# A change to a kernel

A Trainium2 kernel in Tile. Each change is traced through the code before it is run; then its result is given, and at the end why.

## The inputs

From the reference program:

~~~python
D_MODEL = 1024
BATCH = 1
SEQ = 1024
DEPTH = 1
N_MIXERS = 4
N_HEADS = 16
HEAD_DIM = D_MODEL // N_HEADS
BLOCK_Q = 128
CHUNK = 128
GMLP_GROUPS = 8
GMLP_DIM = D_MODEL
LORA_W = 64
LORA_A = 64
LORA_G = 128
N_EXPERTS = 16
N_GROUPS = 4
EXPERTS_PER_GROUP = N_EXPERTS // N_GROUPS
TOP_K = 2
D_EXPERT = 512
ALPHA = (2 * DEPTH) ** 0.25
BETA = (8 * DEPTH) ** -0.25
LN_EPS = 1e-5
GN_EPS = 64e-5
kernel_name = "hybrid_fox_gmlp_stickbreak_rwkv7_grouped_moe"
~~~

The reference program's inputs, by name, type and shape:

~~~text
x: float32 [1, 1024, 1024]
ln1_g: float32 [1, 1024]
ln1_b: float32 [1, 1024]
ln2_g: float32 [1, 1024]
ln2_b: float32 [1, 1024]
fox_w_in: float32 [1, 1024, 4112]
fox_b_f: float32 [1, 16]
fox_w_out: float32 [1, 1024, 1024]
gm_w_in: float32 [0, 1024, 2048]
gm_b_in: float32 [0, 2048]
gm_ln_g: float32 [0, 1024]
gm_ln_b: float32 [0, 1024]
gm_w_s: float32 [0, 8, 128, 128]
gm_b_s: float32 [0, 8, 128]
gm_w_out: float32 [0, 1024, 1024]
sb_w_in: float32 [0, 1024, 3072]
sb_w_out: float32 [0, 1024, 1024]
rw_mu: float32 [0, 6, 1024]
rw_w_rkv: float32 [0, 3, 1024, 1024]
rw_w0: float32 [0, 1024]
rw_w1: float32 [0, 1024, 64]
rw_w2: float32 [0, 64, 1024]
rw_a0: float32 [0, 1024]
rw_a1: float32 [0, 1024, 64]
rw_a2: float32 [0, 64, 1024]
rw_g1: float32 [0, 1024, 128]
rw_g2: float32 [0, 128, 1024]
rw_k_k: float32 [0, 1024]
rw_k_a: float32 [0, 1024]
rw_r_k: float32 [0, 16, 64]
rw_gn_g: float32 [0, 1024]
rw_gn_b: float32 [0, 1024]
rw_w_out: float32 [0, 1024, 1024]
router_w: float32 [1024, 16]
router_b: float32 [16]
moe_w_gate: float32 [1, 16, 1024, 512]
moe_w_up: float32 [1, 16, 1024, 512]
moe_w_down: float32 [1, 16, 512, 1024]
~~~

## The kernel

This version passes the check below. Parts that the changes do not touch are left out, as marked.

~~~python
import math
from contextlib import ExitStack
import numpy as np
import concourse.bass as bass
import concourse.bacc as bacc
import concourse.tile as tile
from concourse import mybir
from concourse.bass_utils import run_bass_kernel_spmd
F32 = mybir.dt.float32
F16 = mybir.dt.float16
BF16 = mybir.dt.bfloat16
I32 = mybir.dt.int32
AF = mybir.ActivationFunctionType
OP = mybir.AluOpType
AX = mybir.AxisListType.X
PSUM = bass.MemoryType.PSUM
DRAM = bass.MemoryType.DRAM
S, D, H, HD = 1024, 1024, 16, 64
NT, KT, NP = S // 128, D // 128, H // 2
E, DE, NG, EG = 16, 512, 4, 4
FT = DE // 128
ALPHA = 2.0 ** 0.25
EPS = 1e-5
WS = 64.0
RWS = 1.0 / WS
PS = 16384.0
VW = 2 * HD + 2
CW = (16.0, 2.0 ** -4, 2.0 ** -12)
BIG = 1e30
CAP = 160
CH = 128
NA, CA, TA = 1, 80, 5
GS = 1024.0
QG = 2
EARLY = ((12, 5), (13, 6))
FETCH = (0,0,1,2,3,5,7,7)
LASTF = 7
NORM = {3:(((0,"vv"),),),4:(((1,"av"),),((2,"av"),),),6:(((4,"av"),),),7:(((3,"vm"),),((5,"av"),),),9:(((7,"ap"),),),11:(((6,"av"),),)}
LASTN = "av,vv".split(",")
ORDER_AT = (5, 7)
PEX = False
NCJ = -(-(S - CAP) // CH)
REG = CAP + NCJ * CH
SLOTS = 2 * S + NA * CA
MAXCH = max(min((SLOTS - k * (CAP + 1)) // CH, k * (NCJ - 1)) + k for k in range(1, E + 1) if k * (CAP + 1) <= SLOTS)
NAMES = ["x", "ln1_g", "ln1_b", "ln2_g", "ln2_b", "fox_w_in", "fox_b_f", "fox_w_out",
         "router_w", "router_b", "moe_w_gate", "moe_w_up", "moe_w_down"]
def dram_ap(t, offset, ap):
    return bass.AP(tensor=t.tensor, offset=t.offset + offset, ap=ap)
class Kern:
    def __init__(self, tc, I, out):
        self.tc, self.nc, self.I, self.out = tc, tc.nc, I, out
        self.fill_q = []
    def split(self, h, l, src, scale, he):
        nc = self.nc
        if he == "act":
            nc.scalar.activation(h, src, AF.Copy, scale=scale)
        else:
            nc.gpsimd.tensor_scalar(h, src, scale, 1.0, op0=OP.mult, op1=OP.mult)
        nc.vector.scalar_tensor_tensor(l, src, scale, h, op0=OP.mult, op1=OP.subtract)
    def tr(self, out, in_):
        n = in_.shape[0]
        self.nc.tensor.transpose(out, in_, self.identf[:n, :n])
    def fill(self, us):
        done = 0
        while us > done and self.fill_q:
            at = next((n for n, u in enumerate(self.fill_q) if len(u) < 3 or u[2] in self.turned[NP - 1]), None)
            if at is None:
                break
            c, f = self.fill_q.pop(at)[:2]
            f()
            done += c
        return done
    def flush(self):
        self.fill(1e9)
    def mm3(self, p, ah, al, bh, bl, first, last):
        nc = self.nc
        nc.tensor.matmul(p, ah, bh, start=first, stop=False)
        nc.tensor.matmul(p, ah, bl, start=False, stop=False)
        return nc.tensor.matmul(p, al, bh, start=False, stop=last)
    def consts(self, pool, tmp):
        nc = self.nc
        jp = tmp.tile([128, 128], I32, name="jp")
        nc.gpsimd.iota(jp, pattern=[[1, 128]], base=0, channel_multiplier=-1)
        self.identf = pool.tile([128, 128], F32, name="identf")
        nc.vector.tensor_scalar(self.identf, jp, 0.0, None, op0=OP.is_equal)
        self.identh = pool.tile([128, 128], F16, name="identh")
        nc.vector.tensor_copy(self.identh, self.identf)
        self.before = pool.tile([128, 128], BF16, name="before")
        nc.vector.tensor_scalar(self.before, jp, 0.0, None, op0=OP.is_gt)
        self.ones = pool.tile([128, 128], BF16, name="ones")
        nc.vector.memset(self.ones, 1.0)
    def front(self, pv, ps):
# ... lines 94 to 97 left out
        def load_x(t):
            xr[t] = pv.tile([128, D], F32, name="xr", bufs=3)
            nc.sync.dma_start(xr[t], x[t * 128:(t + 1) * 128, :])
        wv0, wv1 = ((pv.tile([128, KT, 512], F16, name=f"wvh{i}"), pv.tile([128, KT, 512], F16, name=f"wvl{i}"))
                    for i in range(2))
        def load_wv(half, wv, he):
            for k, m in ((0,1),(1,1),(2,1),(3,1),(4,2),(6,2)) if half == 0 else ((0, 2), (2, 2), (4, 2), (6, 2)):
                r = pv.tile([128, 2, 512], F32, name="wvr", bufs=4)[:, :m, :]
                ks = slice(k, k + m)
                nc.sync.dma_start(r, w_k[:, ks, 2048 + half * 512:2048 + (half + 1) * 512])
                self.split(wv[0][:, ks, :], wv[1][:, ks, :], r, WS, he)
        def transp_x(t):
            ts = slice(t * 128, (t + 1) * 128)
            if t >= 2:
                hl = pv.tile([128, 2, D], F16, name="xhl", bufs=2)
# ... lines 113 to 117 left out
            for c in range(2):
                p = ps.tile([128, 4, 128], F32, name="xp", bufs=2)
# ... lines 120 to 131 left out
        wfr = pv.tile([128, KT, H], F32, name="wfr")
        nc.sync.dma_start(wfr, w_k[:, :, 3072:3072 + H])
        bfb = pv.tile([128, H], F32, name="bfb")
        nc.sync.dma_start(bfb, dram_ap(I["fox_b_f"], 0, [[0, 128], [1, H]]))
        wfh = pv.tile([128, KT, H], F16, name="wfh")
        wfl = pv.tile([128, KT, H], F16, name="wfl")
        self.split(wfh, wfl, wfr, WS, "pool")
        pf = ps.tile([128, NT, H], F32, name="pf")
# ... lines 140 to 159 left out
        def sm(name):
            return pv.tile([128, NT, H], F32, name=name)
# ... lines 162 to 178 left out
        pc = ps.tile([H, 2, 512], F32, name="pc")
        for t in range(NT):
            self.tr(pc[:, t // 4, (t % 4) * 128:(t % 4 + 1) * 128], lf[:, t, :])
        lfT = pv.tile([H, S], F32, name="lfT")
        nc.vector.tensor_copy(lfT, pc.rearrange("p a b -> p (a b)"))
        zeros = pv.tile([H, 1], F32, name="zeros")
        nc.gpsimd.memset(zeros, 0.0)
        cT = pv.tile([H, S], F32, name="cT")
        nc.vector.tensor_tensor_scan(cT, lfT, zeros.to_broadcast([H, S]), 0.0, op0=OP.add, op1=OP.add)
        cp = pv.tile([H, 3, S], F16, name="cp")
        r1, r2 = (pv.tile([H, S], F32, name=f"cr{n}", tag="xr", bufs=3) for n in range(2))
# ... lines 190 to 195 left out
        zt = pv.tile([128, D], F32, name="zt")
        nc.gpsimd.memset(zt, 0.0)
        nc.sync.dma_start(self.acc[S:, :], zt)
    def v_units(self, t, half, wv):
# ... lines 200 to 202 left out
        def unit(k):
            if k == 0:
                st["p"] = self.psj.tile([128, 512], F32, name="pj", bufs=2)
# ... lines 206 to 216 left out
    QKG = [(0, 0), (1, 1024), (2, 3088)]
    def load_w(self, hp, step=None):
        nc = self.nc
        at = 0
        for n, off in self.QKG:
            h = self.wp.tile([128, KT, 128], F16, name="wh", bufs=3)
            l = self.wp.tile([128, KT, 128], F16, name="wl", bufs=3)
            self.W[hp, n] = (h, l)
            for c in range(2):
                def load(n=n, off=off, c=c):
                    r = self.wp.tile([128, 4, 128], F32, name="wr", bufs=3)
                    ks = slice(4 * c, 4 * c + 4)
                    nc.sync.dma_start(r, self.w_k[:, ks, off + hp * 128:off + (hp + 1) * 128])
                    return self.W[hp, n][0][:, ks, :], self.W[hp, n][1][:, ks, :], r
                if step is None:
                    self.split(*load(), WS, "pool")
                else:
                    self.load_split(load, step + (0, 2, 6, 8, 11, 13)[at])
                at += 1
    def load_split(self, load, step):
        def late(tiles):
            with self.tc.issue_after(self.mn.ins), self.tc.issue_after(self.gated.ins):
                self.split(*tiles, WS, "pool")
        self.later.append((step - 4, lambda: self.later.append((step, lambda t=load(): late(t)))))
    def load_c(self, hp):
        for j in range(2):
            o = (1 - j) * 64
            c = self.c_d[2 * hp + j]
            self.nc.sync.dma_start(self.QB[hp % 2][o + 3:o + 6, j, :], c)
            self.nc.sync.dma_start(self.KX[hp % 2][o:o + 3, 2 * j + 1, :], c)
    def bias_rows(self):
        nc, wk = self.nc, self.wk
        w = wk.tile([3, 2, S], F16, name="cw", tag="s", bufs=3)
        for n, sign in enumerate((1.0, -1.0)):
            nc.gpsimd.memset(w[:, n, :], sign * CW[0])
            for m in (1, 2):
                nc.gpsimd.affine_select(w[:, n, :], w[:, n, :], pattern=[[0, S]], compare_op=OP.is_gt,
                                        fill=sign * CW[m], base=m, channel_multiplier=-1)
        self.QB = [wk.tile([128, 2, S], F16, name=f"qb{n}") for n in range(2)]
        self.KX = [wk.tile([128, 4, S], F16, name=f"kx{n}") for n in range(2)]
        for q, k in zip(self.QB, self.KX):
            for j in range(2):
                o = (1 - j) * 64
                nc.gpsimd.memset(q[o:o + 64, j, :], 0.0)
                nc.vector.memset(k[o:o + 64, 2 * j + 1, :], 0.0)
                nc.sync.dma_start(q[o:o + 3, j, :], w[:, 0, :])
                nc.sync.dma_start(k[o + 3:o + 6, 2 * j + 1, :], w[:, 1, :])
        self.identb = wk.tile([128, 128], BF16, name="identb")
        nc.vector.tensor_copy(self.identb, self.identf)
        self.mask = wk.tile([128, 128], BF16, name="mask")
        nc.vector.tensor_scalar(self.mask, self.before, BIG, None, op0=OP.mult)
    def proj_units(self, hp):
        nc, wk = self.nc, self.wk
        st = {}
        def unit(n, c, k):
            h, l = self.W[hp, n]
            cs = slice(c * 512, (c + 1) * 512)
            if k == 0:
                st["p"] = self.psj.tile([128, 512], F32, name="pj", bufs=2)
            p = st["p"]
            if n < 2:
                self.mm3(p, h[:, k, :], l[:, k, :], self.xTh[:, k, cs], self.xTl[:, k, cs],
                         k == 0, k == KT - 1)
            else:
                t = k // 2
                ts = slice(c * 512 + t * 128, c * 512 + (t + 1) * 128)
                for kk in range(k % 2 * 4, k % 2 * 4 + 4):
                    self.mm3(p[:, t * 128:(t + 1) * 128], self.xTh[:, kk, ts], self.xTl[:, kk, ts],
                             h[:, kk, :], l[:, kk, :], kk == 0, kk == KT - 1)
            if k < KT - 1:
                return
            with self.tc.high_priority():
                evac(n, c, p, cs)
        def evac(n, c, p, cs):
            if n == 2:
                sg = self.SG[hp, c] = wk.tile([128, 512], F32, name="sg", bufs=3)
                nc.scalar.activation(sg, p, AF.Tanh, scale=0.5 * RWS)
                nc.gpsimd.tensor_scalar(sg, sg, 0.5, 0.5, op0=OP.mult, op1=OP.add)
                return
            if n == 0 and c == 0:
                self.QA[hp] = wk.tile([128, 2, S], F16, name="qa", bufs=2)
            sc = -RWS * HD ** -0.5 if n == 0 else RWS
            for j in range(2):
                a, o = (slice(h * 64, (h + 1) * 64) for h in (j, 1 - j))
                if n == 0:
                    hi = self.QA[hp][a, j, cs]
                    nc.scalar.activation(hi, p[a], AF.Copy, scale=sc)
                    nc.vector.scalar_tensor_tensor(self.QB[hp % 2][a, j, cs], p[a], sc, hi, op0=OP.mult, op1=OP.subtract)
                    nc.scalar.activation(self.QA[hp][o, j, cs], p[a], AF.Copy, scale=sc)
                else:
                    hi = self.KX[hp % 2][a, 2 * j:2 * j + 2, cs]
                    nc.scalar.activation(hi, p[a, None, :].to_broadcast([64, 2, 512]), AF.Copy, scale=sc)
                    nc.vector.scalar_tensor_tensor(self.KX[hp % 2][o, 2 * j, cs], p[a], sc, hi[:, 0, :], op0=OP.mult,
                                                   op1=OP.subtract)
        return [(0.66, lambda n=n, c=c, k=k: unit(n, c, k)) for n in range(3) for c in range(2)
                for k in range(KT)]
    def attn_s(self, hp, i, j, ps):
        nc, wk = self.nc, self.wk
        n = (i + 1) * 128
        qb = slice(i * 128, (i + 1) * 128)
        sp = ps.tile([128, S], F32, name="sp", bufs=2)
        for c in range((n + 511) // 512):
            ks = slice(512 * c, min(n, 512 * (c + 1)))
            nc.tensor.matmul(sp[:, ks], self.QA[hp][:, j, qb], self.KX[hp % 2][:, 2 * j, ks], start=True, stop=False)
            nc.tensor.matmul(sp[:, ks], self.QB[hp % 2][:, j, qb], self.KX[hp % 2][:, 2 * j + 1, ks], start=False,
                             stop=ks.stop < n)
        nc.tensor.matmul(sp[:, n - 128:n], self.identb, self.mask, start=False, stop=True)
        mn = wk.tile([128, 1], F32, name="mn", bufs=4)
        self.mn = nc.vector.tensor_reduce(mn, sp[:, :n], axis=AX, op=OP.min)
        s = wk.tile([128, S], F32, name="s", bufs=3)
        nc.scalar.activation(s[:, :n], sp[:, :n], AF.Exp, scale=-1.0, bias=mn)
        hl = wk.tile([128, 2 * S], F16, name="hl", bufs=3)[:, :2 * n]
        nc.scalar.activation(hl[:, :n], s[:, :n], AF.Copy, scale=PS)
        nc.vector.scalar_tensor_tensor(hl[:, n:], s[:, :n], PS, hl[:, :n], op0=OP.mult, op1=OP.subtract)
        pT = wk.tile([128, 2 * NT, 128], F16, name="pT", bufs=5)[:, :2 * (i + 1), :]
        nc.sync.dma_start_transpose(pT, hl)
        return pT
    def attn_o(self, hp, i, j, pT, ps):
        nc, wk = self.nc, self.wk
        hd = 2 * hp + j
        nb = QG if hp < NP - 1 else 1
        if i % nb == 0 and j == 0:
            self.o_ps = ps.tile([128, QG, 2, HD + 1], F32, name="ops", bufs=2)
        V = self.V[hd // 8]
        vo = hd % 8 * VW
        vh, vl = slice(vo, vo + HD + 1), slice(vo + HD + 2, vo + VW)
        o = self.o_ps[:, i % nb, j, :]
        for b in range(i + 1):
            nc.tensor.matmul(o, pT[:, b, :], V[b][:, vh], start=(b == 0), stop=False)
            nc.tensor.matmul(o[:, :HD], pT[:, b, :], V[b][:, vl], start=False, stop=False)
            nc.tensor.matmul(o, pT[:, i + 1 + b, :], V[b][:, vh], start=False, stop=(b == i))
        if j == 0 or i % nb < nb - 1:
            return
        T = self.o_ps[:, :nb]
        r = wk.tile([128, QG, 2, 1], F32, name="ro", bufs=2)[:, :nb]
        nc.vector.reciprocal(r, T[:, :, :, HD:])
        x = wk.tile([128, QG, 2, HD], F32, name="ox", bufs=1)[:, :nb]
        nc.vector.tensor_tensor(x, T[:, :, :, :HD], r.to_broadcast([128, nb, 2, HD]), op=OP.mult)
        sg = self.SG[hp, i // 4].rearrange("p (a b c) -> p a b c", b=2, c=HD)[:, (i + 1 - nb) % 4:i % 4 + 1]
        self.gated = nc.gpsimd.tensor_tensor(x, x, sg, op=OP.mult)
        gh, gl = (wk.tile([128, QG, 2, HD], F16, name=f"g{n}", bufs=2)[:, :nb] for n in "hl")
        nc.scalar.activation(gh, x, AF.Copy)
        nc.gpsimd.tensor_tensor(gl, x, gh, op=OP.subtract)
        ts = slice((i + 1 - nb) * 128, (i + 1) * 128)
        def turn():
            for g, oT in ((gh, self.oTh), (gl, self.oTl)):
                nc.sync.dma_start_transpose(oT[:, hp, ts].rearrange("p (a b) -> p a b", b=128),
                                            g.rearrange("p a b c -> p (a b c)"))
            self.turned[hp].add(i)
        self.later.append((self.now + 2, turn))
    def pairs(self, ps):
        LA = 4
        self.bias_rows()
        self.later = []
        todo = [(hp, i, j) for hp in range(NP) for i in ((0,1,6,7,2,3,4,5) if hp < NP - 1 else range(NT)) for j in range(2)]
        per = len(todo) // NP
        self.load_c(0)
        self.fill_q += self.proj_units(0)
        self.load_w(1)
        gates = 2 * KT
        step = (3 * gates * 0.66 + 0.195 * sum(range(1, NT + 1)) * 2) / per
        due = step
        ready = {}
        def start(n):
            if n < len(todo):
                hp = todo[n][0]
                if n % per == 0:
                    while len(self.fill_q) > gates:
                        self.fill(0.1)
                    if hp + 1 < NP:
                        self.load_c(hp + 1)
                        if hp + 2 < NP:
                            self.load_w(hp + 2, n - LA + 11)
                        self.fill_q += self.proj_units(hp + 1)
                ready[n] = self.attn_s(*todo[n], ps)
        for n in range(LA):
            start(n)
        for n, (hp, i, j) in enumerate(todo):
            if n == per * (NP - 1):
                self.flush()
                self.wp_guard.__exit__(None, None, None)
                self.mid_begin()
                for t in range(4):
                    self.fill_q += [u + (t,) if k == KT - 1 else u for k, u in enumerate(self.out_units(t, 0))]
                step, due = 2.3, 0
            start(n + LA)
            if n >= per * (NP - 1):
                due += step - 0.085 * (i + 1) - (0.11 * (todo[n + LA][1] + 1) if n + LA < len(todo) else 0)
                due -= self.fill(due)
            elif n + LA < len(todo):
                due += step - 0.085 * (i + 1) - 0.11 * (todo[n + LA][1] + 1)
                due -= self.fill(due)
            self.now = n
            for at in sorted(self.later, key=lambda t: t[0]):
                if at[0] <= n or n > per * (NP - 1):
                    self.later.remove(at)
                    at[1]()
            self.attn_o(hp, i, j, ready.pop(n), ps)
            if hp in (4, 5) and n % 4 == 0:
                self.load_wo0((n - 4 * per) // 4)
        while self.later:
            self.later.pop(0)[1]()
        self.flush()
    def mid_begin(self):
        tc, nc, I = self.tc, self.nc, self.I
        p2 = self.p2 = self.st.enter_context(tc.tile_pool(name="p2", bufs=1, side="left", reuse_waits="tile"))
        w1 = self.big.tile([128, 2, KT, 512], F16, name="wo1", tag="xTh")
        self.wo[1] = (w1[:, 0], w1[:, 1])
        for k in range(0, KT, 2):
            r = self.wk.tile([128, 2, 512], F32, name="wor", tag="qa", bufs=2)
            nc.sync.dma_start(r, self.wo_k[:, k:k + 2, 512:])
            self.split(w1[:, 0, k:k + 2, :], w1[:, 1, k:k + 2, :], r, WS, "act" if k % 4 else "pool")
        ring = self.big.tile([128, 4, D], F32, name="ring", tag="xTl")
        self.RES = {t: ring[:, t, :] for t in range(4)}
        self.XA = {}
        self.gb = [p2.tile([128, D], F32, name=f"gb{i}") for i in range(2)]
        for t, n in zip(self.gb, ("ln1_g", "ln1_b")):
            nc.sync.dma_start(t, dram_ap(I[n], 0, [[0, 128], [1, D]]))
        self.rw = p2.tile([128, KT, E], F32, name="rw", tag="xh", bufs=2)
        nc.sync.dma_start(self.rw, I["router_w"].rearrange("(k p) e -> p k e", p=128))
        self.rwh, self.rwl = (p2.tile([128, KT, E], F16, name=n) for n in ("rwh", "rwl"))
        self.split(self.rwh, self.rwl, self.rw, WS, "pool")
        self.rb = p2.tile([128, E], F32, name="rb")
        nc.sync.dma_start(self.rb, dram_ap(I["router_b"], 0, [[0, 128], [1, E]]))
        def io(name, n, pattern, base, cm=0, dt=F32):
            t = p2.tile([128, n], dt, name=name)
            nc.gpsimd.iota(t, pattern=pattern, base=base, channel_multiplier=cm,
                           allow_small_or_imprecise_dtypes=True)
            return t
        self.wdesc = io("wdesc", E, [[-1, E]], E)
        self.wasc = io("wasc", E, [[1, E]], 1)
        self.tokid = io("tokid", NT, [[128, NT]], 0, 1, F16)
        self.place = io("place", CAP, [[1, CAP]], 0, 0, F16)
        self.spare = io("spare", 1, [[0, 1]], S, 1)
        self.tg = p2.tile([128, NT, 2, 4], F16, name="tg")
        nc.gpsimd.memset(self.tg[:, :, :, 1], 1.0)
        nc.gpsimd.tensor_copy(self.tg[:, :, :, 0], self.tokid[:, :, None].to_broadcast([128, NT, 2]))
        self.oh = p2.tile([128, NT, 2, E], BF16, name="ohs")
        self.rank = p2.tile([128, NT, 2], F32, name="rank")
        self.asum = None
        self.LA, self.LG, self.idx, self.dst, self.gate, self.HH = {}, {}, {}, {}, {}, {}
    def load_wo0(self, k):
        nc = self.nc
        if k == 0:
            w0 = self.big.tile([128, 2, KT, 512], F16, name="wo0", tag="v0")
            self.wo[0] = (w0[:, 0], w0[:, 1])
        def load():
            r = self.wp.tile([128, 512], F32, name="wr", bufs=3)
            nc.sync.dma_start(r, self.wo_k[:, k, :512])
            return self.wo[0][0][:, k, :], self.wo[0][1][:, k, :], r
        self.load_split(load, self.now + 4)
    def out_units(self, t, c):
# ... lines 469 to 471 left out
        def unit(k):
            if k == 0:
                self.OP[t, c] = self.psj.tile([128, 512], F32, name="pj", bufs=2)
# ... lines 475 to 477 left out
            if k == KT - 1:
                xa = self.p2.tile([128, 512], F32, name="xh", bufs=2)
# ... lines 480 to 491 left out
    def ln(self, res, eps, cut):
        nc, pool, (g, b) = self.nc, self.p2, self.gb
        st = pool.tile([128, 2, 6], F32, name="bst", bufs=2)
        for c in range(2):
            nc.vector.bn_stats(st[:, c, :], res[:, c * 512:(c + 1) * 512])
        mv = pool.tile([128, 2], F32, name="mv", bufs=2)
        nc.vector.bn_aggr(mv, st)
        mean = mv[:, 0:1]
        v, vh, y, a = (pool.tile([128, 1], F32, name=n, bufs=2) for n in ("lv", "lvh", "ly", "la"))
# ... lines 501 to 504 left out
        for _ in range(3):
# ... lines 506 to 509 left out
    def norm1(self, t):
        nc = self.nc
        res = self.RES[t]
        cut = [slice(0, D // 2), slice(D // 2, D)] if t >= 7 else [slice(0, D)]
        self.ln(res, EPS * WS * WS, cut)
        ts = slice(t * 128, (t + 1) * 128)
        hl = self.hl = self.p2.tile([128, 2, D], F16, name="hlr", bufs=1)
        for c in cut:
            nc.scalar.activation(hl[:, 0, c], res[:, c], AF.Copy)
            nc.vector.tensor_tensor(hl[:, 1, c], res[:, c], hl[:, 0, c], op=OP.subtract)
        (nc.scalar if t >= 6 else nc.sync).dma_start(self.hl_d[ts, :], hl.rearrange("p a d -> p (a d)"))
    def logits(self, t, tiles):
        nc, ps = self.nc, self.psr
        if t == tiles[0]:
            self.PR = ps.tile([128, 2 * len(tiles) + 12, E], F32, name="pr", bufs=1)
        hT = self.p2b.tile([128, 2 * KT, 128], F16, name="hT", bufs=1)
# ... lines 526 to 529 left out
        else:
            for c in range(2):
                p = ps.tile([128, 2, KT // 2, 128], F16, name="tp", bufs=2)
# ... lines 533 to 539 left out
    def route(self, tiles):
        nc, p2, ps = self.nc, self.p2b, self.psr
        nt, t0 = len(tiles), tiles[0]
        lg, rk = self.PR[:, :nt], self.PR[:, nt:2 * nt]
        def sm(name, shape=(E,), dt=F32):
            return p2.tile([128, nt] + list(shape), dt, name=name, bufs=1)
        def bt(c):
            return c[:, None, :].to_broadcast([128, nt, c.shape[-1]])
        V = nc.vector
# ... lines 549 to 569 left out
        def v4(a):
            return a.rearrange("p t (a b) -> p t a b", b=EG)
        def f4(a):
            return a.rearrange("p t a b -> p t (a b)")
        def bc(a):
            return a[:, :, :, None].to_broadcast([128, nt, NG, EG])
# ... lines 576 to 591 left out
        ns = self.p2.tile([128, E], F32, name="asums")
        self.asum = self.p2.tile([128, E], BF16, name="asum", bufs=2)
# ... lines 594 to 608 left out
        for q in (0, 1, 2) if prev is None else (2,0,1):
# ... lines 610 to 615 left out
            if prev is None:
                self.LA[q] = p2.tile([128, E], F32, name=f"la{q}")
                V.tensor_copy(self.LA[q][:m, :ne], ll)
            else:
                self.idx[o] = p2.tile([128, E], I32, name=f"idx{q}")
                self.indexed = V.tensor_tensor(self.idx[o][:m, :ne], ll, self.LA[q][:m, :ne], op=OP.add)
        if prev is None:
            self.idxa = p2.tile([128, NA], I32, name="idxa")
# ... lines 624 to 634 left out
        og = p2.tile([128, nt, 2, 3, E], F16, name="og", tag="pd")
# ... lines 636 to 638 left out
        for q in (0, 1, 2) if prev is None else (2,0,1):
# ... lines 640 to 645 left out
            if prev is None:
                self.LG[q] = p2.tile([128, 3, E], F32, name=f"lg{q}")
# ... lines 648 to 653 left out
    def targets(self, key, m, ne, idx, lg):
        nc, p2 = self.nc, self.p2b
        dst = self.dst[key] = p2.tile([128, ne], I32, name=f"dst{key}")
        gate = self.gate[key] = p2.tile([128, ne], F32, name=f"gate{key}")
        e = p2.tile([128, E], F32, name="dste", bufs=2)[:m, :ne]
        nc.vector.tensor_scalar(e, lg[:m, 0, :ne], 0.0, self.spare[:m, :], op0=OP.is_equal, op1=OP.mult)
        nc.vector.tensor_tensor(dst[:m, :], e, idx[:m, :ne], op=OP.add)
        nc.vector.tensor_tensor(gate[:m, :], lg[:m, 1, :ne], lg[:m, 2, :ne], op=OP.add)
        nc.vector.tensor_scalar(gate[:m, :], gate[:m, :], RWS / GS, None, op0=OP.mult)
    def pad(self):
        nc, p2 = self.nc, self.p2
        tot = self.psr.tile([128, E], F32, name="tot", tag="pr", bufs=1)
        nc.tensor.matmul(tot, self.ones, self.asum, start=True, stop=True)
        d, m = (self.p2b.tile([128, NA], F32, name=n) for n in ("padd", "padm"))
        nc.vector.tensor_scalar(d, tot[:, :NA], -1.0, float(CA), op0=OP.mult, op1=OP.add)
        nc.vector.tensor_scalar(m, d, 0.0, self.identf[:, 0:1], op0=OP.max, op1=OP.mult)
        ns = p2.tile([128, E], BF16, name="asum", bufs=2)
        nc.vector.tensor_copy(ns, self.asum)
        nc.vector.tensor_tensor(ns[:, :NA], self.asum[:, :NA], m, op=OP.add)
        self.asum = ns
    def load_chunk(self, n):
# ... lines 675 to 683 left out
        h = pool.tile(shape, F16, name=f"mh{kind}{sfx}")
        l = pool.tile(shape, F16, name=f"ml{kind}{sfx}")
        nk = 1024 // shape[2]
        for c in range(shape[1] // nk):
            if n == 3 * NA:
                if c % 2 == 0:
                    both = self.p3b.tile([128, 2, nk, shape[2]], F32, name="raww", tag=("mh2b", "ml2b")[c // 2])
                r = both[:, c % 2]
            else:
                r = self.p3a.tile([128, nk, shape[2]], F32, name="raw", tag="raw", bufs=5)
# ... lines 694 to 703 left out
    JOBS = [(e, 0, CA) for e in range(NA)] + [(e, CA, CAP - CA) for e in range(NA)] + [(e, 0, CAP) for e in range(NA, E)]
    @staticmethod
    def parts(job):
        e, o, n = job
        return [(o + a, min(128, n - a)) for a in range(0, n, 128)]
    LISTS = [(0, 128, E), (128, CAP - 128, E), (CA, CAP - CA, NA)]
    def gather_first(self, xg):
# ... lines 711 to 713 left out
        xT = self.XT[job] = self.p2b.tile([128, 2 * KT, n], F16, name="xT0")
# ... lines 715 to 717 left out
        for c in range(0, 2 * KT, 8):
            p = self.psr.tile([128, 8, n], F16, name="xq", tag="tp", bufs=2)
# ... lines 720 to 722 left out
    def gather(self, job):
        nc = self.nc
        e, jo, jn = job
        xT = self.p3b.tile([128, 2 * KT, CAP], F16, name="xT", bufs=2)[:, :, :jn]
        for q, (o, n) in enumerate(self.parts(job)):
            xg = self.p3b.tile([128, 2 * D], F16, name=f"xg{q}", bufs=2)
# ... lines 729 to 734 left out
            for c in range(8 if n > 64 and e >= NA else 0, 2 * KT, 8):
                p = self.psr.tile([128, 8, n], F16, name="xq", tag="tp", bufs=2)
# ... lines 737 to 740 left out
    def up_mm(self, gu, job, f):
        e, jo, n = job
        gh, gl = self.MW[3 * e]
        uh, ul = self.MW[3 * e + 1]
        xT = self.XT[job]
        fs = slice(f * 128, (f + 1) * 128)
        for q, (wh, wl) in enumerate(((gh, gl), (uh, ul))):
            for k in range(KT):
                self.mm3(gu[:, q, :], wh[:, k, fs], wl[:, k, fs], xT[:, k, :], xT[:, KT + k, :],
                         k == 0, k == KT - 1)
    def up(self, job, f, ps):
        nc, p3b = self.nc, self.p3b
        e, jo, n = job
        if f == 0:
            self.HH[job] = p3b.tile([128, FT, 2, n], F16, name="hh", bufs=2)
        hh, hl = self.HH[job][:, :, 0, :], self.HH[job][:, :, 1, :]
        fs = slice(f * 128, (f + 1) * 128)
        gu = ps.tile([128, 2, n], F32, name="gu", bufs=3)
        with self.tc.issue_after(self.exp_in.ins) if e < NA and jo == 0 and f >= 2 else ExitStack():
            self.up_mm(gu, job, f)
        t = p3b.tile([128, n], F32, name="t", bufs=2)
        a = p3b.tile([128, n], F32, name="a", bufs=2)
# ... lines 763 to 767 left out
    def down(self, job, ps):
# ... lines 769 to 776 left out
        if big:
            (o, n), = big
            mb = slice(o - jo, o - jo + n)
            p = ps.tile([128, 2, 512], F32, name="yp", bufs=1)
        first = job in self.JOBS[:NA]
        for cc in ((0,), (1,)) if end or first else ((0, 1),):
# ... lines 783 to 791 left out
          if 1:
            if big and 1 in cc:
                if last:
                    self.last_rows(job, o, n, [p[:n, c, :] for c in range(2)])
                else:
                    yr = p3b.tile([128, D], F32, name="yr0", bufs=1)
# ... lines 798 to 806 left out
    def down_small(self, job, o, n):
# ... lines 808 to 813 left out
        yT = self.YT[job] = p3b.tile([128, KT, n], F32, name="yT", bufs=1)
        if n > 32:
            p = self.psr.tile([128, KT, n], F32, name="yp2", tag="pr", bufs=1)
# ... lines 817 to 821 left out
        else:
            p = self.psr.tile([128, KT, 2, n], F32, name="yp2", tag="pr", bufs=1)
# ... lines 824 to 829 left out
            yl = self.p2b.tile([128, KT, n], F32, name="yl", tag="pd", bufs=1)
            nc.scalar.activation(yl, p[:, :, 1, :], AF.Copy)
            nc.vector.tensor_tensor(yT, p[:, :, 0, :], yl, op=OP.add)
    def key(self, job, o):
        return "a" if job in self.JOBS[:NA] else o
    def part_gate(self, job, o, n):
        return self.gate[self.key(job, o)][:n, job[0]:job[0] + 1]
    def add_rows(self, job, o, n, yr):
        self.nc.gpsimd.indirect_dma_start(
            out=self.acc, out_offset=bass.IndirectOffsetOnAxis(ap=self.dst[self.key(job, o)][:n, job[0]:job[0] + 1], axis=0),
            in_=yr[:n, :], in_offset=None, compute_op=OP.add)
    def rows(self, job):
        nc, p3b, ps = self.nc, self.p3b, self.psr
        for o, n in self.parts(job):
# ... lines 844 to 846 left out
            yr = None if job == self.JOBS[-1] else p3b.tile([64, D], F32, name="yr1", bufs=1)
            pq = []
            for c in range(2):
                p = ps.tile([64, 512], F32, name="yq", tag="tp", bufs=2)
# ... lines 851 to 860 left out
    def slots(self):
        nc, p3, ps = self.nc, self.p2, self.psr
        def sm(name, shape, dt=F32):
            return p3.tile([128] + shape, dt, name=name, bufs=1)
        tot = ps.tile([128, E], F32, name="tot", tag="pr", bufs=1)
# ... lines 866 to 875 left out
        exc = p3.tile([128, E, NCJ], F32, name="exc", tag="lim", bufs=1)
        nc.vector.tensor_tensor(exc, inc, val, op=OP.subtract)
        self.exc, self.val, self.inc, self.zero = exc, val, inc, zero
        add = sm("add", [E])
        nc.gpsimd.iota(add, pattern=[[REG, E]], base=0, channel_multiplier=0, allow_small_or_imprecise_dtypes=True)
        pr, su = self.p2b.tile([128, NT * 2, E], F32, name="prd", tag="pd", bufs=1), sm("sum", [NT * 2])
# ... lines 882 to 886 left out
    def chunks(self):
        nc, p2, po = self.nc, self.p2, self.p3b
        self.lst = self.p2b.tile([2, 128], I32, name="lst")
        pid = po.tile([128, 1], F32, name="pid")
        nc.gpsimd.iota(pid, pattern=[[0, 1]], base=0, channel_multiplier=1, allow_small_or_imprecise_dtypes=True)
        fld = po.tile([128, 2, E, NCJ], F32, name="fld")
# ... lines 893 to 896 left out
        eq, dump, lf = po.tile([128, E, NCJ], F32, name="eq"), po.tile([128, E, NCJ], F32, name="edump"), po.tile([128, 2], F32, name="lf")
# ... lines 898 to 901 left out
        pl = self.psr.tile([128, 2, 128], F32, name="pl", tag="tp", bufs=2)
        self.tr(pl[0:2, 0, :], lf)
        nc.vector.tensor_copy(self.lst, pl[0:2, 0, :])
        onesf, diag = po.tile([128, 128], F32, name="onesf"), po.tile([128, 128], F32, name="diag")
# ... lines 906 to 908 left out
        self.vsb = self.p2b.tile([128, 128], F32, name="vsb")
        nc.vector.tensor_copy(self.vsb, pl[:, 1, :])
        self.nch = self.p2b.tile([1, 1], I32, name="nch")
        nc.vector.tensor_copy(self.nch, self.inc[0:1, E - 1, NCJ - 1:NCJ])
    def order(self):
        nc, V, p2, po = self.nc, self.nc.vector, self.p2, self.p3b
        A, q, C = (po.tile([128, NT, E], d, name=n) for n, d in (("ordA", F32), ("ordq", F32), ("ordC", BF16)))
        x, pos = po.tile([128, NT], F32, name="ordx"), po.tile([128, NT], F32, name="ordp")
# ... lines 917 to 920 left out
        rk = self.psr.tile([128, NT + 1, E], F32, name="ordr", tag="tp", bufs=2)
# ... lines 922 to 925 left out
        rks, inc = po.tile([128, NT + 1, E], F32, name="ordt"), po.tile([128, E], F32, name="ordi")
# ... lines 927 to 933 left out
        viol, nz = po.tile([128, 1], F32, name="ordv"), po.tile([128, 1], F32, name="ordn")
# ... lines 935 to 938 left out
        self.again = self.p2b.tile([1, 1], I32, name="again")
        V.tensor_copy(self.again, viol[0:1, :])
        place = self.p2b.tile([128, S], F16, name="places", tag="ohr")
        nc.gpsimd.iota(place, pattern=[[1, S]], base=0, channel_multiplier=0, allow_small_or_imprecise_dtypes=True)
        self.R = []
        for pool, tag in ((p2, "hlr"), (self.p2b, "res"), (self.p2b, "hT")):
            r = pool.tile([128, 2, S], F16, name="ordR", tag=tag)
            self.R += [r[:, 0, :], r[:, 1, :]]
        self.R += [p2.tile([128, S], F16, name="ordR", tag="xh", bufs=2) for _ in range(2)]
        for n in range(NT):
            V.tensor_scalar(self.R[n], place, pos[:, n:n + 1], None, op0=OP.is_equal)
        here, late = po.tile([128, NT], F32, name="ordh"), po.tile([128, NT], F32, name="ordl")
# ... lines 951 to 953 left out
    def perm(self):
        nc, V = self.nc, self.nc.vector
        ll = self.psr.tile([128, NT], F32, name="perm", tag="tp", bufs=2)
        for i in range(NT):
            for n in range(NT):
                nc.tensor.matmul(ll[:, i:i + 1], self.R[n][:, i * 128:(i + 1) * 128], self.tokid[:, n:n + 1],
                                 start=(n == 0), stop=(n == NT - 1))
        self.gidx, self.sidx = (self.p2b.tile([128, NT], I32, name=n) for n in ("gidx", "sidx"))
        V.tensor_copy(self.gidx, ll)
        V.tensor_tensor(self.sidx, self.late, ll, op=OP.add)
    def room(self, i):
        if not self.ROOM:
            for t in (self.p2.tile([128, D], F32, name="fr", tag="hlr"), self.p2b.tile([128, D], F32, name="fr", tag="res"),
                      self.p2b.tile([128, D], F32, name="fr", tag="hT")):
                self.ROOM.append(t)
        if len(self.ROOM) <= i < 5:
            self.ROOM.append(self.p3b.tile([128, D], F32, name="fr", tag="xg0", bufs=2))
        if len(self.ROOM) <= i:
            for tag in ("mh0a", "ml0a", "mh1a", "ml1a"):
                t = self.p3a.tile([128, 2, D], F32, name="fr", tag=tag)
                self.ROOM += [t[:, 0, :], t[:, 1, :]]
        return self.ROOM[i]
    def behind(self):
        st = ExitStack()
        for ins in self.mark:
            st.enter_context(self.tc.issue_after(ins.ins))
        return st
    def fetch(self, idx, n, i):
        r = self.room(i)
        self.nc.gpsimd.indirect_dma_start(out=r[:n, :], out_offset=None, in_=self.acc[:S, :],
                                          in_offset=bass.IndirectOffsetOnAxis(ap=idx, axis=0))
        return r[:n, :]
    def put(self, idx, r):
        put = self.nc.gpsimd.indirect_dma_start(out=self.out, out_offset=bass.IndirectOffsetOnAxis(ap=idx, axis=0),
                                          in_=r, in_offset=None, bounds_check=S - 1, oob_is_err=False)
        self.tc.declare_no_dep(put.ins, group="out", reason="rows of their own")
        self.tc.add_to_no_dep_group("out", put.ins)
    def step(self, k):
        for i in range(NT):
            if FETCH[i] == k:
                self.FR[i] = self.fetch(self.gidx[:, i:i + 1], 128, i)
        if k == LASTF:
            job = self.JOBS[-1]
            self.AG = {o: self.fetch(self.idx[o][:n, job[0]:job[0] + 1], n, NT + q) for q, (o, n) in enumerate(self.parts(job))}
        for group in NORM.get(k, ()):
            with self.behind():
                self.norm2(self.p2b, [(self.FR[i], self.FR[i], on) for i, on in group])
                for i, on in group:
                    self.put(self.sidx[:, i:i + 1], self.FR[i])
    def last_rows(self, job, o, n, ps):
        e = job[0]
        ag, gate = self.AG[o], self.part_gate(job, o, n)
        r = self.LR[o] = self.room(NT + (2 if n > 64 else 3))[:n, :]
        for c in range(2):
            cs = slice(c * 512, (c + 1) * 512)
            self.nc.vector.scalar_tensor_tensor(r[:, cs], ps[c], gate, ag[:, cs], op0=OP.mult, op1=OP.add)
        y = self.p3b.tile([128, D], F32, name="lry", tag="yr0" if n > 64 else "yr1", bufs=1)[:n, :]
        self.norm2(self.p2b, [(r, y, LASTN[n > 64])])
        self.put(self.dst[o][:n, e:e + 1], y)
    def again_all(self):
# ... lines 1014 to 1017 left out
        with tc.For_i(0, k, 1):
# ... lines 1019 to 1023 left out
            with tc.tile_pool(name="py", bufs=1, side="right") as py:
                for t in range(NT):
                    ts = slice(t * 128, (t + 1) * 128)
                    r = py.tile([128, D], F32, name="rr", bufs=3)
# ... lines 1028 to 1030 left out
    def overflow(self, n):
        tc, nc, I, lst = self.tc, self.nc, self.I, self.lst
        with tc.tile_pool(name="po", bufs=1, side="right") as po, \
                tc.tile_pool(name="pso", bufs=1, space=PSUM) as ps:
            with tc.For_i(0, n, 1) as i:
                ev = nc.values_load(lst[1:2, bass.ds(i, 1)], engines=[mybir.EngineType.SP], min_val=0, max_val=E - 1)
                idx, dst = po.tile([128, 1], I32, name="oidx"), po.tile([128, 1], I32, name="odst")
                lg, g, e = po.tile([128, 4], F32, name="olg"), po.tile([128, 1], F32, name="og"), po.tile([128, 1], F32, name="oe")
                vs = po.tile([128, 1], F32, name="ovs")
                nc.sync.dma_start(vs, self.vsb[:, bass.ds(i, 1)])
                off = po.tile([128, NT * 2], F32, name="ooff")
                nc.vector.tensor_scalar(off, self.pos, vs, None, op0=OP.subtract)
                R = po.tile([128, NT * 2, CH], F16, name="oR")
                pi = ps.tile([128, 4], F32, name="oidxp")
# ... lines 1045 to 1054 left out
                for kind, nm in enumerate(("moe_w_gate", "moe_w_up", "moe_w_down")):
                    wt = po.tile([128, FT, D] if kind == 2 else [128, KT, DE], F32, name=f"ow{kind}")
# ... lines 1057 to 1059 left out
                xp = po.tile([128, 2 * D], F16, name="oxp")
                nc.gpsimd.indirect_dma_start(out=xp, out_offset=None, in_=self.hl_d,
                                             in_offset=bass.IndirectOffsetOnAxis(ap=idx[:, 0:1], axis=0))
                xg = po.tile([128, D], F32, name="oxg")
                nc.vector.tensor_tensor(xg, xp[:, :D], xp[:, D:], op=OP.add)
                xT = po.tile([128, KT, 128], F32, name="oxT")
                yT = po.tile([128, KT, 128], F32, name="oyT")
                y = po.tile([128, D], F32, name="oy")
                hT = po.tile([128, FT, 128], F32, name="ohT")
                a = po.tile([128, 128], F32, name="oa")
                def trans(dst, src):
                    for c in range(2):
                        p = ps.tile([128, 4, 128], F32, name="op", bufs=2)
                        for k in range(4):
                            self.tr(p[:, k, :], src(4 * c + k))
                        nc.vector.tensor_copy(dst[:, c * 512:(c + 1) * 512], p.rearrange("p a b -> p (a b)"))
                trans(xT.rearrange("p k t -> p (k t)"), lambda k: xg[:, k * 128:(k + 1) * 128])
                for f in range(FT):
                    gu = ps.tile([128, 2, 128], F32, name="ogu", bufs=2)
# ... lines 1079 to 1085 left out
                for d in range(KT):
                    p = ps.tile([128, 128], F32, name="oyp", bufs=2)
# ... lines 1088 to 1095 left out
    def norm2(self, po, group):
        nc, V, (g, b) = self.nc, self.nc.vector, self.gb
        n, m = len(group), group[0][0].shape[0]
        mv, v, y, a = (po.tile([128, n, k], F32, name=f, bufs=2)[:m] for f, k in (("fmv", 2), ("fv", 1), ("fy", 1), ("fa", 1)))
        gm, bm = g[:m, :], b[:m, :]
        for q, (x, r, (st_on, on)) in enumerate(group):
            if st_on == "a":
                junk = r if r is not x else self.p2.tile([128, D], F16, name="fjunk", tag="xh", bufs=2)[:m, :]
                st = po.tile([128, 8], F32, name="fst", bufs=2)[:m]
# ... lines 1105 to 1112 left out
            else:
                bst = po.tile([128, 2, 6], F32, name="fbst", bufs=2)[:m]
# ... lines 1115 to 1122 left out
        for _ in range(3):
# ... lines 1124 to 1137 left out
    def run(self):
# ... lines 1139 to 1141 left out
        self.turned = [set() for _ in range(NP)]
# ... lines 1143 to 1145 left out
        with ExitStack() as st:
            self.st = st
            dr = st.enter_context(tc.tile_pool(name="dr", bufs=1, space=DRAM))
            self.c_d = dr.tile([H, 3, S], F16, name="c_d")
            self.hl_d = dr.tile([S, 2 * D], F16, name="hl_d")
            self.acc = dr.tile([S + 128, D], F32, name="acc")
            keep = self.keep = st.enter_context(tc.tile_pool(name="keep", bufs=1, side="left"))
            st0 = st.enter_context(ExitStack())
            ot = st0.enter_context(tc.tile_pool(name="ot", bufs=1, side="right"))
            self.oTh = ot.tile([128, KT, S], F16, name="oTh")
            self.oTl = ot.tile([128, KT, S], F16, name="oTl")
            big = self.big = st0.enter_context(tc.tile_pool(name="big", bufs=1, side="right"))
            self.xTh = big.tile([128, KT, S], F16, name="xTh")
            self.xTl = big.tile([128, KT, S], F16, name="xTl")
            v0 = big.tile([128, NT, 8 * VW], F16, name="v0")
            v1 = [big.tile([128, 2, 8 * VW], F16, name=f"v1{c}") for c in range(NT // 2)]
            self.V = [[v0[:, t, :] for t in range(NT)], [v1[t // 2][:, t % 2, :] for t in range(NT)]]
            self.wp_guard = tc.tile_pool(name="wp", bufs=1, side="left")
            self.wp = self.wp_guard.__enter__()
            psj_g = tc.tile_pool(name="psj", bufs=1, space=PSUM, side="right")
            self.psj = psj_g.__enter__()
            with tc.tile_pool(name="pv", bufs=1, side="right") as pv, \
                    tc.tile_pool(name="ps1", bufs=1, space=PSUM) as ps:
# ... lines 1169 to 1171 left out
            with tc.tile_pool(name="wk", bufs=1, side="right", reuse_waits="tile") as self.wk, \
                    tc.tile_pool(name="ps2", bufs=1, space=PSUM, reuse_waits="tile") as ps:
                self.psr = ps
                self.pairs(ps)
            self.p2b = st.enter_context(tc.tile_pool(name="p2b", bufs=1, side="left", reuse_waits="tile"))
            p3a_g = tc.tile_pool(name="p3a", bufs=1, side="left", reuse_waits="tile")
            self.p3a = p3a_g.__enter__()
            with tc.tile_pool(name="ps3", bufs=1, space=PSUM, reuse_waits="tile") as self.psr:
                ring = [self.big.tile([128, D], F32, name=f"ring{c}", tag=f"v1{c}") for c in range(4)]
                for t in range(4, NT):
                    self.RES[t] = ring[t - 4] if t < NT - 1 else self.p2b.tile([128, D], F32, name="res")
# ... lines 1183 to 1194 left out
                p3b_g = tc.tile_pool(name="p3b", bufs=1, side="right", reuse_waits="tile")
                self.p3b = p3b_g.__enter__()
                with tc.tile_pool(name="ps4", bufs=1, space=PSUM, reuse_waits="tile") as ps:
                    jobs = self.JOBS
                    for q, job in enumerate(jobs):
# ... lines 1200 to 1209 left out
                        if q == len(jobs) - 2:
                            for i, n in enumerate(("ln2_g", "ln2_b")):
                                self.gb[i] = self.p2.tile([128, D], F32, name=f"gb{i}")
# ... lines 1213 to 1239 left out
def kernel(**inputs):
    arrays = [np.ascontiguousarray(inputs[n]) for n in NAMES]
    nc = bacc.Bacc("TRN2", target_bir_lowering=False, num_devices=1)
    I = {}
    for n, a in zip(NAMES, arrays):
        I[n] = nc.dram_tensor(f"in_{n}_dram", a.shape, mybir.dt.from_np(a.dtype), kind="ExternalInput").ap()
    out = nc.dram_tensor("out_0_dram", (1, S, D), F32, kind="ExternalOutput").ap()
    with tile.TileContext(nc) as tc:
        Kern(tc, I, out[0]).run()
    res = run_bass_kernel_spmd(nc, [{f"in_{n}_dram": a for n, a in zip(NAMES, arrays)}], core_ids=[0])
    return res.results[0]["out_0_dram"]
~~~

## The check

Each version is built for the chip and then run in the instruction-level simulator with its race detector on. The run must end, and the outputs must be finite and agree with the reference within bounds. A version can fail by a data race, a semaphore race, a deadlock, NaN or inf, wrong values, a read of memory that it has not written, or a refusal by the build. The simulator fills memory that was never written with NaN and refuses most reads of bytes that still belong to an earlier tile. Tile gives a tile its slot at its first write; tiles of one tag take their slots in the order in which the code first writes them, while other ready work may be reordered; a deadlock over slots is found when the kernel is built.

## Change 1, to the kernel above

~~~diff
--- before.py
+++ after.py
@@ -25,6 +25,7 @@
 RWS = 1.0 / WS
 PS = 16384.0
 VW = 2 * HD + 2
+ORDER = [(i, j) for p in ((0, 6), (2, 4)) for q in range(2) for j in range(2) for i in (p[0] + q, p[1] + q)]
 CW = (16.0, 2.0 ** -4, 2.0 ** -12)
 BIG = 1e30
 CAP = 160
@@ -64,7 +65,7 @@
     def fill(self, us):
         done = 0
         while us > done and self.fill_q:
-            at = next((n for n, u in enumerate(self.fill_q) if len(u) < 3 or u[2] in self.turned[NP - 1]), None)
+            at = next((n for n, u in enumerate(self.fill_q) if len(u) < 3 or self.turns[NP - 1].get(u[2], 1e9) <= self.now), None)
             if at is None:
                 break
             c, f = self.fill_q.pop(at)[:2]
@@ -231,11 +232,11 @@
                 if step is None:
                     self.split(*load(), WS, "pool")
                 else:
-                    self.load_split(load, step + (0, 2, 6, 8, 11, 13)[at])
+                    self.load_split(load, step[at])
                 at += 1
     def load_split(self, load, step):
         def late(tiles):
-            with self.tc.issue_after(self.mn.ins), self.tc.issue_after(self.gated.ins):
+            with self.tc.issue_after(self.mn.ins), self.tc.issue_after(self.gated.ins) if self.gated else ExitStack():
                 self.split(*tiles, WS, "pool")
         self.later.append((step - 4, lambda: self.later.append((step, lambda t=load(): late(t)))))
     def load_c(self, hp):
@@ -246,7 +247,7 @@
             self.nc.sync.dma_start(self.KX[hp % 2][o:o + 3, 2 * j + 1, :], c)
     def bias_rows(self):
         nc, wk = self.nc, self.wk
-        w = wk.tile([3, 2, S], F16, name="cw", tag="s", bufs=3)
+        w = wk.tile([3, 2, S], F16, name="cw", tag="s", bufs=2)
         for n, sign in enumerate((1.0, -1.0)):
             nc.gpsimd.memset(w[:, n, :], sign * CW[0])
             for m in (1, 2):
@@ -258,7 +259,7 @@
             for j in range(2):
                 o = (1 - j) * 64
                 nc.gpsimd.memset(q[o:o + 64, j, :], 0.0)
-                nc.vector.memset(k[o:o + 64, 2 * j + 1, :], 0.0)
+                nc.gpsimd.memset(k[o:o + 64, 2 * j + 1, :], 0.0)
                 nc.sync.dma_start(q[o:o + 3, j, :], w[:, 0, :])
                 nc.sync.dma_start(k[o + 3:o + 6, 2 * j + 1, :], w[:, 1, :])
         self.identb = wk.tile([128, 128], BF16, name="identb")
@@ -323,12 +324,12 @@
         nc.tensor.matmul(sp[:, n - 128:n], self.identb, self.mask, start=False, stop=True)
         mn = wk.tile([128, 1], F32, name="mn", bufs=4)
         self.mn = nc.vector.tensor_reduce(mn, sp[:, :n], axis=AX, op=OP.min)
-        s = wk.tile([128, S], F32, name="s", bufs=3)
+        s = wk.tile([128, S], F32, name="s", bufs=2)
         nc.scalar.activation(s[:, :n], sp[:, :n], AF.Exp, scale=-1.0, bias=mn)
         hl = wk.tile([128, 2 * S], F16, name="hl", bufs=3)[:, :2 * n]
         nc.scalar.activation(hl[:, :n], s[:, :n], AF.Copy, scale=PS)
         nc.vector.scalar_tensor_tensor(hl[:, n:], s[:, :n], PS, hl[:, :n], op0=OP.mult, op1=OP.subtract)
-        pT = wk.tile([128, 2 * NT, 128], F16, name="pT", bufs=5)[:, :2 * (i + 1), :]
+        pT = wk.tile([128, 2 * NT, 128], F16, name="pT", bufs=6)[:, :2 * (i + 1), :]
         nc.sync.dma_start_transpose(pT, hl)
         return pT
     def attn_o(self, hp, i, j, pT, ps):
@@ -336,18 +337,18 @@
         hd = 2 * hp + j
         nb = QG if hp < NP - 1 else 1
         if i % nb == 0 and j == 0:
-            self.o_ps = ps.tile([128, QG, 2, HD + 1], F32, name="ops", bufs=2)
+            self.o_ps[i // nb] = ps.tile([128, QG, 2, HD + 1], F32, name="ops", bufs=2)
         V = self.V[hd // 8]
         vo = hd % 8 * VW
         vh, vl = slice(vo, vo + HD + 1), slice(vo + HD + 2, vo + VW)
-        o = self.o_ps[:, i % nb, j, :]
+        o = self.o_ps[i // nb][:, i % nb, j, :]
         for b in range(i + 1):
             nc.tensor.matmul(o, pT[:, b, :], V[b][:, vh], start=(b == 0), stop=False)
             nc.tensor.matmul(o[:, :HD], pT[:, b, :], V[b][:, vl], start=False, stop=False)
             nc.tensor.matmul(o, pT[:, i + 1 + b, :], V[b][:, vh], start=False, stop=(b == i))
         if j == 0 or i % nb < nb - 1:
             return
-        T = self.o_ps[:, :nb]
+        T = self.o_ps[i // nb][:, :nb]
         r = wk.tile([128, QG, 2, 1], F32, name="ro", bufs=2)[:, :nb]
         nc.vector.reciprocal(r, T[:, :, :, HD:])
         x = wk.tile([128, QG, 2, HD], F32, name="ox", bufs=1)[:, :nb]
@@ -362,13 +363,16 @@
             for g, oT in ((gh, self.oTh), (gl, self.oTl)):
                 nc.sync.dma_start_transpose(oT[:, hp, ts].rearrange("p (a b) -> p a b", b=128),
                                             g.rearrange("p a b c -> p (a b c)"))
-            self.turned[hp].add(i)
+            self.turns[hp][i] = self.now + 3
         self.later.append((self.now + 2, turn))
     def pairs(self, ps):
-        LA = 4
+        LA = 5
+        self.gated = None
         self.bias_rows()
         self.later = []
-        todo = [(hp, i, j) for hp in range(NP) for i in ((0,1,6,7,2,3,4,5) if hp < NP - 1 else range(NT)) for j in range(2)]
+        self.o_ps = {}
+        todo = [(hp, i, j) for hp in range(NP) for i, j in
+                (ORDER if hp < NP - 1 else [(i, j) for i in range(NT) for j in range(2)])]
         per = len(todo) // NP
         self.load_c(0)
         self.fill_q += self.proj_units(0)
@@ -386,7 +390,7 @@
                     if hp + 1 < NP:
                         self.load_c(hp + 1)
                         if hp + 2 < NP:
-                            self.load_w(hp + 2, n - LA + 11)
+                            self.load_w(hp + 2, [n - LA + 11 + m for m in (0, 2, 6, 8, 11, 13)])
                         self.fill_q += self.proj_units(hp + 1)
                 ready[n] = self.attn_s(*todo[n], ps)
         for n in range(LA):
@@ -416,6 +420,7 @@
                 self.load_wo0((n - 4 * per) // 4)
         while self.later:
             self.later.pop(0)[1]()
+        self.now += 3
         self.flush()
     def mid_begin(self):
         tc, nc, I = self.tc, self.nc, self.I
@@ -1139,7 +1144,7 @@
         tc, nc, I = self.tc, self.nc, self.I
         self.w_k = I["fox_w_in"].rearrange("a d c -> (a d) c").rearrange("(k p) c -> p k c", p=128)
         self.W, self.QA, self.SG = {}, {}, {}
-        self.turned = [set() for _ in range(NP)]
+        self.turns = [{} for _ in range(NP)]
         self.wo, self.OP = [None, None], {}
         self.wo_k = I["fox_w_out"].rearrange("a (k p) c -> p (a k) c", p=128)
         self.LR, self.FR, self.ROOM, self.YT, self.p2b, self.MW, self.XG, self.XT, self.sp_n = {}, {}, [], {}, None, {}, {}, {}, 0
~~~

### Trace

1. The hunks in order.
 - `ORDER`: new global list of (i, j).
 - `fill`: the gate on three-field units becomes `self.turns[NP - 1].get(u[2], 1e9) <= self.now`.
 - `load_w`: takes a list of steps. `load_split`: `self.gated` may be None.
 - `bias_rows`: tag `s` goes 3 to 2; one memset moves from vector to gpsimd.
 - `attn_s`: `s` goes 3 to 2, `pT` goes 5 to 6.
 - `attn_o`: `self.o_ps` becomes a dict keyed `i // nb`; `turn` writes `turns[hp][i] = self.now + 3`.
 - `pairs`: `LA = 5`, `gated = None`, `o_ps = {}`, the new `todo`, the list passed to `load_w`, and `self.now += 3` before the last flush.
 - `run`: `turns` is a list of dicts.

2. `ORDER` unrolled: (0,0),(6,0),(0,1),(6,1),(1,0),(7,0),(1,1),(7,1),(2,0),(4,0),(2,1),(4,1),(3,0),(5,0),(3,1),(5,1). These are 16 distinct pairs covering i = 0..7 with both j, so `per` stays 16. Head pair 7 keeps natural order.

3. Two `ops` tiles are now open together. Does one overwrite the other?
 - (0,0) makes `o_ps[0]` and (6,0) makes `o_ps[3]`. A tile holds 2·2·65·4 = 1040 bytes, so one bank each, with `bufs=2`.
 - `o_ps[0]` gets its four groups at positions 0, 2, 4, 6 and is read at 6; `o_ps[3]` at 1, 3, 5, 7, read at 7.
 - `o_ps[1]` is first written at 8 and `o_ps[2]` at 9, after the readers of the slots they take. The next pair's tiles follow the reads at 14 and 15.
 - PSUM stays at sp 4 banks, ops 2, pj 2: eight.

4. Can a group's `start=True` spoil a sibling in the same bank? The Trainium skill says `first_mm` clears the bits of the whole bank but not the data. Each `attn_o` call runs its group from `start=(b == 0)` to `stop=(b == i)` before another group in that tile opens, so a finished sum loses only bits. Interleaved tiles are in different banks.

5. Head pair 7: nb = 1, so keys are 0..7, each made at j = 0. (7,0,0) replaces key 0 after pair 6 finished its own. The read `T = self.o_ps[i // nb][:, :nb]` finds the tile just made.

6. `gh`/`gl` with `bufs=2`: is a tile replaced before its turn is traced? Finishes are at 6, 7, 14, 15; turns at 8, 9, 16, 17. The third tile, at 14, reuses the one turned at 8. At the boundary, finishes 110 and 111 turn at 112 and 113; iteration 113 runs `later` before `attn_o` finishes (7,0,1). Every turn precedes the reuse.

7. `sg`, three slots. `SG[hp, 0]` is now read as late as position 14 (i = 3).
 - Step is (31.68 + 14.04)/16 = 2.8575. At `start(16h)`, reached at n = 16h−5, the queue is drained to 16 gate units of pair h.
 - From that index the allowances are about 2.32, 1.75, 2.24, 1.75, 2.13, or 15.4 units of 0.66 by position 15. So `SG[h, 0]` comes near position 13 into the free third slot, and `SG[h, 1]` around 15 or 16, after the read at 14.
 - Its own first use is at position 7 of pair h. For pair 0 the 16 gates are gone by about n = 4, and the first read is at n = 6.

8. `W` slots, three per name. Splits of `W[hp+2, ·]` fall at positions 6, 8, 12, 14, 17, 19, one earlier than before. Continuing the count, 32 units (gates of hp, then n = 0 of hp+1) are reached at about position 5, and 48 by 11, where the drain forces it; the gates of hp+1 end around 16. So readers of the old tiles are traced before each overwriting split. The fill also precedes `later` within an iteration.

9. Is `self.gated` set before use? The first `late` runs at n = 6, ahead of `attn_o(6)`, the first call that assigns it. It is None then, and the conditional gives `ExitStack()`; the grammar makes `B if c else C` the second item alone. `self.mn` exists from the initial starts.

10. `wr`, three slots, in pairs 4 and 5, where `load_wo0` joins. W loads live at 2–6, 4–8, 8–12, 10–14, 13–17, 15–19; wo loads at 1–4, 5–8, 9–12, 13–16. The greatest overlap is three, at position 15 for instance. wo's last split is at 96 and W's at 99, before `wp` closes at 112.

11. `pT`: at iteration n, `start(n + 5)` makes tile n+5 while n..n+4 are unread, which is six. Tile n−1 was read in the previous iteration.
 Space: `pT` adds 16·2·128·2/2 = 32·128·2 = 8192 bytes if the declared `[128, 2 * NT, 128]` is used, with NT = 8: 16·128·2 = 4096.

12. Correction of step 11: 2·NT = 16, so the slot is 4096 bytes. `s` loses one slot of 1024·4 = 4096, and `cw` (2·1024·2 = 4096) shares it. The net growth is zero. With two `s` slots, `cw` takes one; the second `s` tile waits for the DMAs reading `cw`, which depend only on gpsimd work.

13. The gpsimd memset of `k[o:o + 64, ...]` writes SBUF, legal for that engine. The DMA into rows o+3..o+5 follows it in the code, so Tile orders them.

14. New gate in `fill`, last pair. `self.now` is undefined for the first fills, but two-field units short-circuit on `len(u) < 3`.
 - turn(i = 0) is traced at n = 114 and gives 117; the fill at n = 118 sees now = 117 and accepts it. This is later than the trace of the transposes, so `oTh` is written before the read.
 - Does the delay strand pj? If out units cost 0.66 (that line is left out), about 15 units are asked for through n = 117. The unblocked ones of t = 0 and t = 1 number 14, so t = 2, k = 0 may be traced as a third pj tile before t = 0's last unit.
 - Its first write then waits on t = 0's evacuation. That evacuation needs the i = 0 transposes and earlier units, nothing of t = 2. A slot is given at first write and other ready work is reordered, so no cycle appears. From 118 on, t = 0 finishes first in the queue.

15. End of `pairs`: the remaining turns give at most 127 + 3 = 130, and `now` becomes 130. All held units pass and `flush` drops none.

16. Hidden lines in `out_units` and `run` could still name `self.turned`; this cannot be seen. All printed uses are renamed.

17. Weighing: no printed line yields a fault. The riskiest access is the third pj tile of step 14, closed by t = 0's last unit depending on nothing after it; next are the paired `ops` tiles, closed by the `i // nb` key and two banks. A pass is expected, with some doubt over slot scheduling.

Verdict before the run: it passes the check (chance of passing: 82 in 100).

### Result

The version passed the check. It also gave the right result on a Trainium2 chip.

## Why change 1 passed

A near version read memory that it had not written, or went out of bounds:

~~~text
RuntimeError: Attempt to read data for sbuf tensor wh_1007 (id: 92) accessed memory that's potentially conflicting with
  - wh_1003 (line 223, 
~~~

From that version to this one:

~~~diff
--- before.py
+++ after.py
@@ -377,5 +377,5 @@
         self.load_c(0)
         self.fill_q += self.proj_units(0)
-        self.load_w(1, (1, 2, 5, 6, 10, 11))
+        self.load_w(1)
         gates = 2 * KT
         step = (3 * gates * 0.66 + 0.195 * sum(range(1, NT + 1)) * 2) / per
~~~

It most easily breaks where weight halves are written later than matmuls read them: `proj_units` readers sit in `fill_q`, deferred splits sit in `self.later`, and each iteration fills before it runs `later`.

The near version shows it. With steps `(1, 2, 5, 6, 10, 11)` the second half of `W[1, 2]` is split at n = 11. By the due arithmetic 37 units are traced after n = 10. At n = 11 `start(16)` drains pair 1 to its 16 gates, then `fill(due)` with about 2.26 runs four of them. The unit with k = 1 reads kk = 4 to 7 before that split is traced. The bytes still hold an older tile, hence "wh_1007 ... potentially conflicting with" `wh_1003`; that 1007 is `W[1, 2]` is likely, the message does not say.

`self.load_w(1)` traces all six splits before any reader. The later pairs keep room: `W[2, 2]` is split at 17 and 19 and first read at n = 27; `W[2, 1]` at 12 and 14, first read at n = 21; `W[2, 0]` at 6 and 8, first read at n = 16. The deciding rule, a tile's bytes must be written before the read, comes from the check and the message.

The trace in hindsight. Step 8 came nearest, but it asked only whether old readers precede overwriting splits, not whether new splits precede first readers, which is what the near version breaks.

Step 8 is false for pair 0: "32 units ... are reached at about position 5" holds for later pairs; there 23 are traced after n = 5 and the 32nd comes in n = 9. So "readers of the old tiles are traced before each overwriting split" fails for `W[2, 0]`, first split at 6. The pass shows that this order was no fault in this build.

Step 11's "adds ... 8192 bytes" was corrected to 4096 in step 12. Steps 14 and 16 rested on left-out lines; the pass settles both doubts.

To carry over. When weight splits are deferred to numbered steps, count queued units per iteration and check that each half is split before its first reader is traced, including a drain that jumps the queue and a fill that runs ahead of the deferred list.
